# A change to a kernel

A Trainium2 kernel in raw Bass. Each change is traced through the code before it is run; then its result is given, and at the end why.

## The inputs

From the reference program:

~~~python
D_MODEL = 1024
BATCH = 1
SEQ = 2048
DEPTH = 1
GRID_W = 64
CTX_LEN = 256
ROPE_THETA = 10000.0
Q_BLOCK = 128
EPS = 1e-6
MLA_HEADS = 6
MLA_NOPE = 64
MLA_ROPE = 32
MLA_V = 64
MLA_Q_RANK = 256
MLA_KV_RANK = 128
GQA_HEADS = 6
GQA_KV_HEADS = 2
GQA_HEAD_DIM = 64
CONV_WIDTH = 256
D_FF = 4 * D_MODEL
MLA_OUT = MLA_HEADS * MLA_V
GQA_OUT = GQA_HEADS * GQA_HEAD_DIM
MIX_WIDTH = MLA_OUT + GQA_OUT + CONV_WIDTH
GQA_KV_W = GQA_KV_HEADS * GQA_HEAD_DIM
KV_COLS = MLA_KV_RANK + MLA_ROPE + 2 * GQA_KV_W
Q_COLS = MLA_Q_RANK + GQA_HEADS * GQA_HEAD_DIM
IN_COLS = KV_COLS + Q_COLS + 3 * CONV_WIDTH
ALPHA = (2.0 * DEPTH) ** 0.25
BETA = (8.0 * DEPTH) ** -0.25
N_MOD = 6
kernel_name = "hybrid_mla_gqa_shortconv_dit_trunk"
_drawn_inputs = setup_inputs
def setup_inputs(seed: int = 0) -> dict:
    key = jax.random.key(seed)
    ks = jax.random.split(key, 24)
    nrm = jax.random.normal
    f32 = jnp.float32
    d = D_MODEL
    return {
        "x": nrm(ks[0], (BATCH, SEQ, d), f32),
        "c": nrm(ks[1], (BATCH, d), f32),
        "ctx": nrm(ks[2], (BATCH, CTX_LEN, d), f32),
        "c_ctx": nrm(ks[3], (d,), f32),
        "w_ada": nrm(ks[4], (DEPTH, d, N_MOD * d), f32) * (0.5 * d ** -0.5),
        "b_ada": nrm(ks[5], (DEPTH, N_MOD * d), f32) * 0.01,
        "w_in": nrm(ks[6], (DEPTH, d, IN_COLS), f32) * d ** -0.5,
        "g_cq": 1.0 + 0.1 * nrm(ks[7], (DEPTH, MLA_Q_RANK), f32),
        "w_uq": nrm(ks[8], (DEPTH, MLA_Q_RANK, MLA_HEADS * (MLA_NOPE + MLA_ROPE)), f32) * MLA_Q_RANK ** -0.5,
        "g_ckv": 1.0 + 0.1 * nrm(ks[9], (DEPTH, MLA_KV_RANK), f32),
        "w_ukv": nrm(ks[10], (DEPTH, MLA_KV_RANK, MLA_HEADS * (MLA_NOPE + MLA_V)), f32) * MLA_KV_RANK ** -0.5,
        "g_qn": 1.0 + 0.1 * nrm(ks[11], (DEPTH, GQA_HEAD_DIM), f32),
        "g_kn": 1.0 + 0.1 * nrm(ks[12], (DEPTH, GQA_HEAD_DIM), f32),
        "w_conv": nrm(ks[13], (DEPTH, 3, CONV_WIDTH), f32) * 3.0 ** -0.5,
        "w_o": nrm(ks[14], (DEPTH, MIX_WIDTH, d), f32) * (BETA * MIX_WIDTH ** -0.5),
        "ln1_g": 1.0 + 0.1 * nrm(ks[15], (DEPTH, d), f32),
        "ln1_b": 0.02 * nrm(ks[16], (DEPTH, d), f32),
        "w_mlp1": nrm(ks[17], (DEPTH, d, D_FF), f32) * d ** -0.5,
        "w_mlp2": nrm(ks[18], (DEPTH, D_FF, d), f32) * (BETA * D_FF ** -0.5),
        "ln2_g": 1.0 + 0.1 * nrm(ks[19], (DEPTH, d), f32),
        "ln2_b": 0.02 * nrm(ks[20], (DEPTH, d), f32),
    }
def setup_inputs(seed=0):
    import zlib
    import numpy as np
    out = dict(_drawn_inputs(seed))
    spreads = {}
    factors = {'ctx': 8.0,
     'c_ctx': 8.0,
     'b_ada': 6.302,
     'g_cq': 8.0,
     'w_uq': 7.373,
     'g_ckv': 8.0,
     'g_qn': 8.0,
     'g_kn': 8.0,
     'ln1_b': 2.875,
     'ln2_b': 2.957}
    for name, (base, spread) in spreads.items():
        noise = np.random.default_rng([zlib.crc32(name.encode()), seed]).standard_normal(out[name].shape)
        drawn = base * np.exp(spread * noise) if base else spread * noise
        out[name] = __import__('jax').numpy.asarray(drawn.astype(out[name].dtype))
    for name, factor in factors.items():
        out[name] = (out[name] * factor).astype(out[name].dtype)
    return out
~~~

## The kernel

This version passes the check below. Parts that the changes do not touch are left out, as marked.

~~~python
from contextlib import ExitStack
import numpy as np
import concourse.bass as bass
from concourse import mybir
F32 = mybir.dt.float32
F32R = mybir.dt.float32r
ACT = mybir.ActivationFunctionType
ALU = mybir.AluOpType
AX = mybir.AxisListType
P = 128
D = 1024
T = 2048
CTX = 256
KEYS = CTX + T
KD = D // P
TT = T // P
CT = CTX // P
KT = KEYS // P
HM = 6
HG = 6
HKV = 2
DH = 64
NOPE, ROPE = 64, 32
# ... lines 24 to 30 left out
NCOL = O_CC + CW
BANKS = [(0, 416), (416, 384), (800, 512), (1312, 512)]
NORM = NCOL - 3 * CW - O_CKV
QB = 512
# ... lines 35 to 43 left out
def stage_modulate(nc, g, a):
    with ExitStack() as ctx:
        sb = lambda n, s, d=F32: ctx.enter_context(nc.sbuf_tensor(n, s, d))
        sem = lambda n: early_semaphore(nc, g, n)
        SLOTS = 4
# ... lines 49 to 51 left out
        rows = [sb(f"w_in_rows{i}", [P, NCOL]) for i in range(2)]
        en = sb("cond_e", [P, KD * 2])
        row_sb = sb("ada_rows", [2, NM])
        row_ps = ctx.enter_context(nc.psum_tensor("ada_row_ps", [2, NM], F32))
        ps = ctx.enter_context(nc.psum_tensor("ada_ps", [P, 512], F32))
        const_in, e_done, silu_step = sem("m_const_in"), sem("m_e"), sem("m_silu_step")
        w_in = [sem(f"m_w_in{s}") for s in range(SLOTS)]
# ... lines 59 to 61 left out
        w_hi_set, w_lo_set, xt_in = sem("m_w_hi"), sem("m_w_lo"), sem("m_xt_in")
# ... lines 63 to 141 left out
        sb = lambda n, s, d=F32: ctx.enter_context(nc.sbuf_tensor(n, s, d))
        ps = lambda n, s: ctx.enter_context(nc.psum_tensor(n, s, F32))
        sem = lambda n: early_semaphore(nc, g, "p_" + n)
# ... lines 145 to 188 left out
        def schedule(eng, split, work, out, in_halves=False, between=lambda: None):
# ... lines 190 to 448 left out
def stage_expand(nc, g, a):
    with ExitStack() as ctx:
        sb = lambda n, s, d=F32: ctx.enter_context(nc.sbuf_tensor("e_" + n, s, d))
        ps = lambda n, s: ctx.enter_context(nc.psum_tensor("e_" + n, s, F32))
        sem = lambda n: ctx.enter_context(nc.semaphore("e_" + n))
# ... lines 454 to 478 left out
        raw = lambda t: t.bitcast(F32)
# ... lines 480 to 595 left out
        def _(pe):
            pe.wait_ge(ckv_in[0], 32)
            def products(out, parts):
                for q, (sh, sl, mh, ml) in enumerate(parts):
                    for m, (x, y) in enumerate(((sh, mh), (sh, ml), (sl, mh))):
                        mm = nc.tensor.matmul(out, x, y, start=(q == 0 and m == 0), stop=(q == len(parts) - 1 and m == 2))
# ... lines 602 to 621 left out
            for b in range(NQB):
# ... lines 623 to 635 left out
                for t in range(b * VG, (b + 1) * VG) if b < NVG else ():
                    need(pe, v_set, t - 1)
                    k = slice(t * P, (t + 1) * P)
                    products(v_ps[:, t % 2, 0:HM * DH], [(ckv_hi[:, k], ckv_lo[:, k], ukv_hi[:, 384:], ukv_lo[:, 384:])]).then_inc(v_done, 1)
                    maxima(maxima_at(b, "v", t % VG))
            maxima(last_maxima)
BLK = 2 * QB
MAX_CHUNKS = [(k, min(QB, KEYS - k)) for k in range(0, KEYS, QB)]
MAX_ITEMS = [(s, k) for s in range(BLK // P) for k in range(len(MAX_CHUNKS))]
LOADS_G, LOADS_FIRST = 7, 4
def load_first_heads(eng, g, h, done):
    raw = lambda t: t.bitcast(F32)
    kv = h // (HG // HKV)
    rows, krows = slice(h * DH, (h + 1) * DH), slice(kv * DH, (kv + 1) * DH)
    for part in (slice(0, DH), slice(DH, P)):
        eng.dma_start(raw(g.gk_hh[part, :]), g.kg[0][krows]).then_inc(done, 16)
    for half, part in enumerate((slice(0, DH), slice(DH, P))):
        eng.dma_start(raw(g.gq_hl[part, :]), g.qg[half][rows]).then_inc(done, 16)
def load_heads(eng, g, h, done):
    raw = lambda t: t.bitcast(F32)
    kv = h // (HG // HKV)
    rows, krows = slice(h * DH, (h + 1) * DH), slice(kv * DH, (kv + 1) * DH)
    eng.dma_start(raw(g.gk_lo[0:DH, :]), g.kg[1][krows]).then_inc(done, 16)
    eng.dma_start(raw(g.gq_hm[0:DH, :]), g.qg[0][rows]).then_inc(done, 16)
    eng.dma_start(g.gv[:, :, :], g.vg[kv]).then_inc(done, 16)
# ... lines 661 to 669 stand in the diff
        PER_HEAD = 2 * NBLK
        NSB = HM * PER_HEAD
        BATCH = 6
        NBATCH = KT // BATCH
        NPF = 10
        DVE_STEPS = (9, 10, 11, 15, 16, 17)
        POOL_STEPS = (0, 1, 2, 3, 4, 5, 6, 7, 8, 12, 13, 14)
        NDA, NPA = len(DVE_STEPS) - 1, len(POOL_STEPS)
# ... lines 678 to 683 stand in the diff
        v = [sb("v0", [P, KT, DH]), g.gv]
        pf = [sb(f"pf{i}", [P, BLK]) for i in range(NPF)]
# ... lines 686 to 702 stand in the diff
        o_ps, t_ps = ps("o", [P, QB]), ps("t", [P, QB])
        CHUNKS, ITEMS = MAX_CHUNKS, MAX_ITEMS
        NI = len(ITEMS)
        QUOTA, AHEAD = (36, 36, 44, 44), 14
        upto = [NI]
        for b in range(NSB):
            upto.append(min(upto[-1] + QUOTA[b % PER_HEAD] + (AHEAD if b == 0 else 0), NI * NSB))
        done_by = lambda b, kt: upto[b] + (upto[b + 1] - upto[b]) * min(kt, KT - 1) // (KT - 1)
        items_of = lambda b, kt: range(done_by(b, kt), done_by(b, kt + 1))
# ... lines 712 to 717 stand in the diff
        mx_done, mx_read, col_set, row_done, row_set = (sem(n) for n in ("mx_done", "mx_read", "col_set", "row_done", "row_set"))
        added_d, added_p, acc_set = sem("added_d"), sem("added_p"), sem("acc_set")
        o_copied, den_done, rden_set, nrm_set, o_hi_set, o_lo_set, o_stored = (sem(n) for n in (
            "o_copied", "den_done", "rden_set", "nrm_set", "o_hi_set", "o_lo_set", "o_stored"))
        wa_in = sem("wa_in")
        cv_in = [sem(f"cv_in{i}") for i in range(2)]
        cv_step, cv_set, cv_stored = sem("cv_step"), sem("cv_set"), sem("cv_stored")
        ada_done, ada_set = sem("ada_done"), sem("ada_set")
        block = ctx.enter_context(nc.Block())
        raw = lambda t: t.bitcast(F32)
# ... lines 728 to 731 left out
        def _(sp):
            sp.dma_start(raw(mk_hi[NOPE:QK, :]), g.kpe[0]).then_inc(in_mh, 16)
            sp.dma_start(raw(mk_lo[NOPE:QK, :]), g.kpe[1]).then_inc(in_mh, 16)
            def load_m(h):
                rows = slice(h * NOPE, (h + 1) * NOPE)
                for part, (k, q, done) in enumerate(((mk_hi, mq_hi, in_mh), (mk_lo, mq_lo, in_ml))):
                    sp.dma_start(raw(k[0:NOPE, :]), g.kn[part][rows]).then_inc(done, 16)
                    sp.dma_start(raw(q[0:NOPE, :]), g.qn[part][rows]).then_inc(done, 16)
                    for r in range(2):
                        sp.dma_start(raw(q[NOPE + 16 * r:NOPE + 16 * (r + 1), :]), g.qr[part][r][h * 16:(h + 1) * 16]).then_inc(done, 16)
                sp.dma_start(v[0][:, :, :], g.vm[h]).then_inc(in_mv, 16)
            def load_wa(i):
                col = (M0 + MT * i) * P
                sp.dma_start(wa[:, :, :], a["w_ada"][:, col:col + MT * P].rearrange("(k p) c -> p k c", p=P)).then_inc(wa_in, 16)
            def load_part(n):
                (c, q), s = PARTS[n], n % 2
                first, last = q * CQ - 1, (q + 1) * CQ + 1
# ... lines 749 to 753 left out
            def store_part(n):
                c, q = PARTS[n]
                sp.wait_ge(cv_set, n + 1)
                for part, t in enumerate((c_hi, c_lo)):
                    tiles = slice(q * CQ // P, (q + 1) * CQ // P)
                    sp.dma_start(g.mix[part][tiles, :, 6 + c, :].rearrange("s p t -> p s t"), by_tile(raw(t[:, :]))).then_inc(cv_stored, 16)
            def store(b):
                h = head_of(b) + (0 if is_mla(b) else HM)
                row = slice((h % 2) * DH, (h % 2 + 1) * DH)
                sp.wait_ge(o_lo_set, b + 1)
                for part, t in enumerate((o_hi, o_lo)):
                    for half in range(2):
                        cols = cols_of(b, half)
                        tiles = slice(cols.start // P, cols.stop // P)
                        sp.dma_start(g.mix[part][tiles, row, h // 2, :].rearrange("s p t -> p s t"), by_tile(raw(t[half * DH:(half + 1) * DH, :]))).then_inc(o_stored, 16)
# ... lines 769 to 772 left out
            for b in range(NSB):
                i = head_of(b)
                if b % PER_HEAD == 0 and i:
                    sp.wait_ge(pv_done, NBATCH * b)
                    load_m(i)
                if b % PER_HEAD == NBLK and i + 1 < HM:
                    sp.wait_ge(pv_done, NBATCH * b)
                    load_first_heads(sp, g, i + 1, in_g)
                    load_heads(sp, g, i + 1, in_g)
                if b:
                    store(b - 1)
                if b - 1 in MOD_BLOCKS[:-1]:
                    n = MOD_BLOCKS.index(b - 1)
                    sp.wait_ge(ada_done, 2 * n + 1)
                    load_wa(n + 1)
                if b and part_in(b - 1) is not None:
                    n = part_in(b - 1)
                    store_part(n)
                    if n + 2 < len(PARTS):
# ... lines 792 to 802 stand in the diff
                return added_d, b * NDA + max(steps_of(b, DVE_STEPS, kt) - 1, 1)
            return added_p, b * NPA + max(steps_of(b, POOL_STEPS, kt) - 1, 1)
        @block.gpsimd
        def _(pool):
            nc.gpsimd.memset(cp[0][:, 0:1], 0.0).then_inc(cv_step, 1)
# ... lines 808 to 811 left out
            def conv(n, k):
                (c, q), s = PARTS[n], n % 2
                tap = lambda j: g.gcol[:, 3 + 3 * c + j:4 + 3 * c + j].to_broadcast([P, CQ])
# ... lines 815 to 839 left out
            for b in range(NSB):
                acc, n, part = acc_p[b % 2], 0, part_in(b)
                for j, kt in enumerate(POOL_STEPS):
                    if j == 0:
                        continue
                    pool.wait_ge(exped, b * KT + kt + 1)
# ... lines 846 to 852 left out
                    nc.gpsimd.tensor_tensor(acc[:, :], left[:, :], pf[(b * KT + kt) % NPF][:, :], ALU.add).then_inc(added_p, 1)
# ... lines 854 to 860 left out
        def _(act):
            def row(b):
                for r in range(2):
                    act.wait_ge(row_done, 2 * b + r + 1)
                    if is_mla(b):
                        nc.scalar.activation(mq_hi[QK:QK + 1, cols_of(b, r)], mx[r][QK:QK + 1, :], ACT.Copy).then_inc(row_set, 1)
                    else:
                        nc.scalar.activation(gq_hm[DH:DH + 1, cols_of(b, r)], mx[r][DH:DH + 1, :], ACT.Copy).then_inc(row_set, 1)
            def copy_o(b):
                act.wait_ge(pv_done, NBATCH * (b + 1))
                need(act, nrm_set, b)
                nc.scalar.activation(o_sb[:, :], o_ps[:, :], ACT.Copy).then_inc(o_copied, 1)
            def high(b):
                act.wait_ge(nrm_set, b + 1)
# ... lines 875 to 880 stand in the diff
                    n = b * KT + kt
                    act.wait_ge(scored, n + 1)
                    if n >= NPF:
                        act.wait_ge(pv_done, (n - NPF) // BATCH + 1)
                        act.wait_ge(*den_added(*divmod(n - NPF, KT)))
# ... lines 886 to 891 stand in the diff
            high(NSB - 1)
        @block.vector
        def _(dve):
            nc.vector.memset(raw(mcol[1][:, :, :]), 0.0).then_inc(consts, 1)
# ... lines 896 to 907 left out
            def den_add(b, kt):
# ... lines 909 to 912 left out
                dve.wait_ge(exped, b * KT + kt + 1)
# ... lines 914 to 920 left out
                nc.vector.tensor_tensor(acc[:, :], left[:, :], pf[(b * KT + kt) % NPF][:, :], ALU.add).then_inc(added_d, 1)
# ... lines 922 to 929 left out
            def low(b):
                dve.wait_ge(o_hi_set, b + 1)
                need(dve, o_stored, 64 * b)
                nc.vector.tensor_tensor(o_lo[:, :], o_nrm[:, :], o_hi[:, :], ALU.subtract).then_inc(o_lo_set, 1)
            columns(0)
            nc.vector.memset(raw(mcol[0][:, :, :]), 0.0)
            nc.vector.memset(raw(mk_hi[QK:QK + 1, :]), 1.0).then_inc(consts, 1)
            dve.wait_ge(consts, 2)
            for b in range(NSB):
                for kt in range(KT):
# ... lines 940 to 942 left out
                            columns(b + 1)
                    if kt == BATCH - 1 and b:
# ... lines 945 to 950 stand in the diff
                    if b in MOD_BLOCKS:
                        i = MOD_BLOCKS.index(b)
                    if b in MOD_BLOCKS and kt == ADA_COPY:
                        dve.wait_ge(ada_done, 2 * i + 1)
                        nc.vector.tensor_copy(ada_row[:, :], t_ps[:, :]).then_inc(ada_set, 1)
                    if b in MOD_BLOCKS and kt == ADA_ADD:
                        dve.wait_ge(ada_done, 2 * i + 2)
                        m = slice(M0 + i * MT, M0 + (i + 1) * MT)
                        nc.vector.tensor_tensor(g.mods[:, m, :], t_ps[:, 0:2 * MT].rearrange("p (m c) -> p m c", c=2),
                                                g.b_ada[:, m, None].to_broadcast([P, MT, 2]), ALU.add).then_inc(ada_set, 1)
            normalise(NSB - 1)
            low(NSB - 1)
            dve.wait_ge(ada_set, 2 * len(MOD_BLOCKS))
            nc.vector.tensor_scalar(g.mods[:, 32:40, :], g.mods[:, 32:40, :], 1.0, None, ALU.add).then_inc(ada_set, 1)
        @block.tensor
        def _(pe):
            def item(c):
# ... lines 968 to 970 left out
                for row in range(NSB):
                    if c in (upto[row], upto[row] + 1):
                        pe.wait_ge(row_set, 2 * row + c % 2 + 1)
# ... lines 974 to 978 left out
                first = (b % NBLK) * BLK + s * P
# ... lines 980 to 982 left out
            def lay_row(b):
                pe.wait_ge(col_set, b + 1)
                need(pe, mx_read, upto[b] - NI)
                for r in range(2):
                    for s in range(4):
                        mm = nc.tensor.matmul(mx[r][:, s * P:(s + 1) * P], mcol[0 if is_mla(b) else 1][:, 4 * r + s], g.minus_ident_r[:, :],
                                              start=True, stop=True)
                    mm.then_inc(row_done, 1)
            def scores(b, kt, half, beside):
# ... lines 992 to 1004 left out
                for m, (x, y) in enumerate(ops):
                    mm = nc.tensor.matmul(out, x, y, start=(m == 0), stop=(m == len(ops) - 1))
# ... lines 1007 to 1012 left out
            def values(b, kt):
# ... lines 1014 to 1019 left out
                for half in range(2):
                    mm = nc.tensor.matmul(o_ps[half * DH:(half + 1) * DH, :], v[0 if is_mla(b) else 1][:, kt], pf[n % NPF][:, half * QB:(half + 1) * QB],
# ... lines 1022 to 1024 left out
            def denominators(b):
                pe.wait_ge(added_p, NPA * (b + 1))
                need(pe, nrm_set, b)
                pe.wait_ge(ada_set, 2 * sum(1 for m in MOD_BLOCKS if m <= b))
                for half in range(2):
                    mm = nc.tensor.matmul(t_ps[half * DH:(half + 1) * DH, :], g.ones[:, 0:DH], acc_p[b % 2][:, half * QB:(half + 1) * QB],
                                          start=True, stop=True, skip_group_check=True)
                mm.then_inc(den_done, 1)
            def modulations(i):
                pe.wait_ge(wa_in, 16 * (i + 1))
                need(pe, nrm_set, MOD_BLOCKS[i])
                for k in range(KD):
                    mm = ada_strip(nc, g, t_ps, wa, k)
                mm.then_inc(ada_done, 1)
            def modulation_columns(i):
                pe.wait_ge(ada_set, 2 * i + 1)
                for c in range(MT):
                    mm = nc.tensor.matmul(t_ps[:, 2 * c:2 * c + 2], ada_row[:, c * P:(c + 1) * P], g.sel[:, :], start=True, stop=True)
                mm.then_inc(ada_done, 1)
            lay_row(0)
            for b in range(NSB):
                i = MOD_BLOCKS.index(b) if b in MOD_BLOCKS else None
                for kt in range(KT):
                    for half in range(2):
                        scores(b, kt, half, items_of(b, kt))
                    if i is not None and kt == ADA_TURN:
                        modulation_columns(i)
                    if kt == KT - 1 and b + 1 < NSB:
                        lay_row(b + 1)
                    if kt % BATCH == BATCH - 1:
                        if kt == BATCH - 1 and b:
                            denominators(b - 1)
                        for s in range(kt - BATCH + 1, kt + 1):
# ... lines 1058 to 1064 stand in the diff
                              start=True, stop=True)
    return mm
ORDER = (3, 5, 2, 4, 1, 7, 6)
LEFT = {1: ("11", "22", 1), 2: ("21", "22", 1), 3: ("11", None, 0), 4: ("22", None, 0), 5: ("11", "12", 1), 6: ("21", "11", -1), 7: ("12", "22", -1)}
RIGHT = {1: ("11", "22", 1), 2: ("11", None, 0), 3: ("12", "22", -1), 4: ("21", "11", -1), 5: ("22", None, 0), 6: ("11", "12", 1), 7: ("21", "22", 1)}
NP = len(ORDER)
SLOTS = 8
DIRECT = 3
SUMS = {side: [pos for pos, i in enumerate(ORDER) if table[i][1]] for side, table in (("left", LEFT), ("right", RIGHT))}
def slot_of(j):
    return (4 + j) % SLOTS
def plus(sign):
    return ALU.add if sign > 0 else ALU.subtract
def right_parts(u, i):
    quarter = {"11": u[0][:, 0:4], "21": u[0][:, 4:8], "12": u[1][:, 0:4], "22": u[1][:, 4:8]}
    first, second, sign = RIGHT[i]
    return quarter[first], quarter.get(second), sign
# ... lines 1082 to 1087 left out
def stage_mix(nc, g, a):
    with ExitStack() as ctx:
        sb = lambda n, s, d=F32: ctx.enter_context(nc.sbuf_tensor("o_" + n, s, d))
        ps = lambda n, s: ctx.enter_context(nc.psum_tensor("o_" + n, s, F32))
# ... lines 1092 to 1104 stand in the diff
        RING, SUM_RING = 3, 2
        ring_hi, ring_lo = ([sb(f"ring_{n}{e}", [P, 512], F32R)[:, :] for e in range(RING)] for n in ("hi", "lo"))
# ... lines 1107 to 1120 stand in the diff
        x1_stored = [sem(f"x1_stored{i}") for i in range(2)]
        uc_stored = [sem(f"uc_stored{e}") for e in range(RING)]
# ... lines 1123 to 1129 stand in the diff
                return None if pos < DIRECT else p * (NP - DIRECT) + pos - DIRECT
            return 4 * (NP - DIRECT) + (p - 4) * NP + pos
        def target(p, pos):
            use, j = ring_use(p, pos), p % 4
            if use is None:
                return by_tile(g.slot_hi[slot_of(pos)][:, j, :]), by_tile(g.slot_lo[slot_of(pos)][:, j, :])
            return by_tile(ring_hi[use % RING]), by_tile(ring_lo[use % RING])
        def target_free(eng, p, pos):
            use = ring_use(p, pos)
            if use is not None:
                need(eng, uc_stored[use % RING], 32 * (use // RING))
        sums_before = lambda p, pos: len(SUMS["right"]) * p + SUMS["right"].index(pos)
# ... lines 1142 to 1165 stand in the diff
                for pos in range(NP):
                    use = ring_use(p, pos)
                    if use is None:
                        continue
                    sp.wait_ge(lo_set, NP * p + pos + 1)
                    for part, at in enumerate((ring_hi, ring_lo)):
# ... lines 1172 to 1178 stand in the diff
                sp.dma_start(g.x1[t * P:(t + 1) * P, :], x1[s % 2]).then_inc(x1_stored[s % 2], 16)
            sp.wait_ge(cols_in, 16)
            sp.wait_ge(mlp_in, 32)
# ... lines 1182 to 1184 left out
            for i in range(2):
                sp.wait_ge(x1_stored[i], 16 * (TT // 2))
        @block.scalar
        def _(act):
            def load_x(s):
                t = TILE[s]
                if s >= 2:
                    act.wait_ge(y_read, s - 1)
# ... lines 1193 to 1201 stand in the diff
                need(act, lo_set, NP * (s // 2))
                for k in range(KD):
# ... lines 1204 to 1206 left out
            def highs(p):
                for pos, i in enumerate(ORDER):
                    first, second, sign = right_parts(u, i)
                    hi, lo = target(p, pos)
                    target_free(act, p, pos)
                    if second is None:
                        act.wait_ge(u_set, 2 * p + 2)
                    else:
                        act.wait_ge(sum_set, sums_before(p, pos) + 1)
                        first = total[sums_before(p, pos) % SUM_RING]
                    nc.scalar.activation(hi, first, ACT.Copy).then_inc(hi_set, 1)
            for s in range(TT):
                if s:
                    stream(s - 1)
                act.wait_ge(var_set, s + 1)
                nc.scalar.activation(rstd[:, :], var[:, :], ACT.Sqrt, scale=-2.0).then_inc(std_set, 1)
                if s + 2 < TT:
# ... lines 1224 to 1226 left out
            stream(TT - 1)
        @block.vector
        def _(dve):
            dve.wait_ge(cols_in, 16)
            nc.vector.tensor_tensor(u_cols[:, 0:KD], ln_cols[:, 0:KD], g.mods[:, 32:40, 0], ALU.mult)
# ... lines 1232 to 1240 stand in the diff
            def work(s):
                seen, at = [0], r[s % 2]
# ... lines 1243 to 1246 left out
                dve.wait_ge(y_done, s + 1)
# ... lines 1248 to 1252 left out
                nc.vector.scalar_tensor_tensor(out=at, in0=x[s % 2], scalar=ALPHA, in1=at, op0=ALU.mult, op1=ALU.add).then_inc(y_read, 1)
                dve.wait_ge(y_read, s + 1)
# ... lines 1255 to 1264 left out
                nc.vector.tensor_scalar(at, at, mv[:, 0:1], rstd[:, 0:1], ALU.subtract, ALU.mult).then_inc(normed, 1)
# ... lines 1266 to 1273 left out
            def lows(p):
                for pos, i in enumerate(ORDER):
                    first, second, sign = right_parts(u, i)
# ... lines 1277 to 1279 left out
                    if second is not None:
                        first = total[sums_before(p, pos) % SUM_RING]
                    nc.vector.tensor_tensor(lo, first, hi, ALU.subtract).then_inc(lo_set, 1)
# ... lines 1283 to 1287 left out
        def _(pool):
            def sums(p):
                for pos in SUMS["right"]:
                    first, second, sign = right_parts(u, ORDER[pos])
# ... lines 1292 to 1295 left out
                    nc.gpsimd.tensor_tensor(total[k % SUM_RING], first, second, plus(sign)).then_inc(sum_set, 1)
            pool.wait_ge(rows_in, 32)
            for s in range(TT):
                if s and (s - 1) % 2:
                    sums((s - 1) // 2)
        @block.tensor
# ... lines 1302 to 1316 stand in the diff
                pe.wait_ge(gate_step, 2)
                need(pe, u_set, s)
# ... lines 1319 to 1328 stand in the diff
        ps = lambda n, s: ctx.enter_context(nc.psum_tensor("f_" + n, s, F32))
        sem = lambda n: ctx.enter_context(nc.semaphore("f_" + n))
        raw = lambda t: t.bitcast(F32)
        flat = lambda t: t.rearrange("p c n -> p (c n)")
        sb = lambda n, s, d=F32: ctx.enter_context(nc.sbuf_tensor("f_" + n, s, d))
        slot_hi, slot_lo = g.slot_hi, g.slot_lo
        work, small = sb("work", [P, 12, 512]), g.cond_pad[:, :, :].rearrange("p k c -> p (k c)")[:, 0:144]
        with nc.sbuf_tensor("f_wx", [P, 2 * NP, 512], F32R) as wx:
# ... lines 1337 to 1340 left out
        bank = ps("bank", [P, 8, 512])
# ... lines 1342 to 1353 left out
        PRODS = [(hf, i) for hf in range(2) for i in ORDER2]
        CH = NQ // 2
# ... lines 1356 to 1413 left out
        LAST = len(PRODS) - 1
# ... lines 1415 to 1833 left out
        def _(pool):
# ... lines 1835 to 1855 left out
            def tail(n, pos):
                if n or pos not in SUMS["right"]:
                    return
                first, second, sign = right_parts(tail_u, ORDER[pos])
# ... lines 1860 to 1871 left out
        def _(pe):
            for n in range(PAIRS):
                hf, q = divmod(n, NQ)
                for pos in range(NP):
# ... lines 1876 to 1887 left out
                    for k in range(4):
                        for j, (w, x) in enumerate(((left, slot_hi), (left, slot_lo), (left_lo, slot_hi))):
                            mm = nc.tensor.matmul(by_pair(bank[:, m % 8, :]), w[:, k], x[s][:, :, k * P:(k + 1) * P], start=(k == 0 and j == 0), stop=(k == 3 and j == 2))
# ... lines 1891 to 1893 left out
            def two(pr, tt, s, f, start, stop):
                tok = slice(tt * P, (tt + 1) * P)
                for j, (x, y) in enumerate(((slot_hi, slot_hi), (slot_hi, slot_lo), (slot_lo, slot_hi))):
                    mm = nc.tensor.matmul(bank[:, 4 * (pr % 2) + tt, :], x[s][:, f, tok], y[s][:, 2 + f, :], start=(start and j == 0), stop=(stop and j == 2))
                return mm
            for pr in range(LAST):
# ... lines 1900 to 1904 left out
                for c in range(CH):
                    cc = pr * CH + c
                    pe.wait_ge(clo, 2 * cc + 2)
                    for f in range(2):
                        for tt in range(4):
# ... lines 1910 to 1916 left out
                            mm = two(pr, tt, chunk_slot(cc), f, c == 0 and f == 0, c == CH - 1 and f == 1)
# ... lines 1918 to 1929 left out
            for tt in range(4):
                for c in range(TOGETHER, CH):
                    cc = LAST * CH + c
                    pe.wait_ge(clo, 2 * cc + 2)
                    for f in range(2):
                        mm = two(LAST, tt, chunk_slot(cc), f, False, c == CH - 1 and f == 1)
                mm.then_inc(tt_done, 1)
def make_shared(nc, ctx, a):
    g = Shared()
    g.early = []
    sb = lambda n, s, d=F32: ctx.enter_context(nc.sbuf_tensor(n, s, d))
# ... lines 1941 to 1947 left out
    g.low = sb("low", [P, 4096], F32R)
# ... lines 1949 to 1958 left out
    g.qn, g.qr = dram("s_qn", [2, HM * NOPE, T]), dram("s_qr", [2, 2, HM * 16, T])
    g.kn = dram("s_kn", [2, HM * NOPE, KEYS])
    g.vm = dram("s_vm", [HM, P, KT, DH])
    g.mix = dram("s_mix", [2, TT, P, KD, P])
# ... lines 1963 to 1965 left out
    return g
STAGES = [stage_modulate, stage_project, stage_expand, stage_attend, stage_mix, stage_mlp]
# ... lines 1968 to 1973 stand in the diff
        for stage in stages or STAGES:
            if stage is stage_expand:
                w_in.close()
# ... lines 1977 to 1993 stand in the diff
    row, col = (t // 64).astype(np.float32), (t % 64).astype(np.float32)
    out = []
    for dim in (DH, ROPE):
        n = dim // 4
        inv = (np.float32(10000.0) ** (-np.arange(n, dtype=np.float32) / np.float32(n))).astype(np.float32)
        ang = np.concatenate([row[:, None] * inv, col[:, None] * inv], axis=-1)
        out += [np.cos(ang).astype(np.float32), np.sin(ang).astype(np.float32)]
    return out
def lay_out(x, c, ctx, c_ctx, w_ada, b_ada, w_in, g_cq, w_uq, g_ckv, w_ukv, g_qn, g_kn,
            w_conv, w_o, ln1_g, ln1_b, w_mlp1, w_mlp2, ln2_g, ln2_b):
    f = lambda t: np.ascontiguousarray(t)
    tiles = lambda t: f(t.reshape(-1, P, KD, P).transpose(0, 3, 2, 1))
# ... lines 2006 to 2041 left out
~~~

## The check

Each version is built for the chip and then run in the instruction-level simulator with its race detector on. The run must end, and the outputs must be finite and agree with the reference within bounds. A version can fail by a data race, a semaphore race, a deadlock, NaN or inf, wrong values, a read of memory that it has not written, or a refusal by the build. The simulator fills memory that was never written with NaN and refuses most reads of bytes that still belong to an earlier tile.

## Change 1, to the kernel above

~~~diff
--- before.py
+++ after.py
@@ -661,9 +661,38 @@
 def ada_strip(nc, g, out, w, k):
     strip = slice(32 * (k % 4), 32 * (k % 4) + 32)
     return nc.tensor.matmul(out[strip, :], g.cond_pad[:, k], w[:, k, :], start=(k < 4), stop=(k >= KD - 4), skip_group_check=True)
+def open_slots(nc, g):
+    g.heads.close()
+    sb = lambda n, s, d: g.ctx.enter_context(nc.sbuf_tensor(n, s, d))
+    front = sb("slots", [P, 14, 4, 512], F32R)
+    first, second = (g.low[:, 2048 * n:2048 * (n + 1)].rearrange("p (j n) -> p j n", j=4) for n in range(2))
+    f = [front[:, n] for n in range(14)]
+    g.slot_hi = f[0:4] + [first, f[9], f[10], f[8]]
+    g.slot_lo = f[4:8] + [f[11], f[12], f[13], second]
+    g.u = sb("stream", [P, 4, 512], F32)
+    flat = lambda t: t.rearrange("p c n -> p (c n)")
+    g.wo_hi, g.wo_lo = ([flat(t[k // 2][:, 2 * (k % 2):2 * (k % 2) + 2, :]) for k in range(KD)] for t in (g.slot_hi, g.slot_lo))
+    tiles = lambda t: t.rearrange("p c (k t) -> p (c k) t", t=P)
+    g.m_hi = [tiles(g.slot_hi[7][:, 2 * i:2 * i + 2, :]) for i in range(2)]
+    g.m_lo = [tiles(g.slot_lo[7][:, 2 * (1 - i):2 * (1 - i) + 2, :]) for i in range(2)]
+    sem = lambda n: g.ctx.enter_context(nc.semaphore("o_" + n))
+    g.w_in = [sem(f"w_in{i}") for i in range(len(g.rows))]
+    g.w_hi_set, g.w_lo_set, g.y_done = sem("w_hi_set"), sem("w_lo_set"), sem("y_done")
+    g.mix_in = [sem(f"mix_in{i}") for i in range(2)]
+def load_mix(eng, g, s):
+    for part, m in enumerate((g.m_hi, g.m_lo)):
+        eng.dma_start(m[s % 2].bitcast(F32), g.mix[part][MIX_TILES[s]]).then_inc(g.mix_in[s % 2], 16)
+def mix_row(nc, pe, g, y, s, k):
+    for n, (x_, w_) in enumerate(((g.m_hi, g.wo_hi), (g.m_hi, g.wo_lo), (g.m_lo, g.wo_hi))):
+        for half in range(2):
+            mm = nc.tensor.matmul(y[:, half, :], x_[s % 2][:, k], w_[k][:, half * 512:(half + 1) * 512],
+                                  start=(k == 0 and n == 0), stop=(k == KD - 1 and n == 2))
+    return mm
+MIX_TILES = [hf * 8 + half * 4 + j for hf in range(2) for j in range(4) for half in range(2)]
 def stage_attend(nc, g, a):
     with ExitStack() as ctx:
-        sb = lambda n, s, d=F32: ctx.enter_context(nc.sbuf_tensor("a_" + n, s, d))
+        mem = ctx.enter_context(ExitStack())
+        sb = lambda n, s, d=F32: mem.enter_context(nc.sbuf_tensor("a_" + n, s, d))
         ps = lambda n, s: ctx.enter_context(nc.psum_tensor("a_" + n, s, F32))
         sem = lambda n: ctx.enter_context(nc.semaphore("a_" + n))
         NBLK = T // BLK
@@ -678,6 +707,13 @@
         head_of = lambda b: b // PER_HEAD
         is_mla = lambda b: b % PER_HEAD >= NBLK
         cols_of = lambda b, half: slice((b % NBLK) * BLK + half * QB, (b % NBLK) * BLK + (half + 1) * QB)
+        M0, MT = 16, 4
+        MOD_BLOCKS = (0, 2, 4, 6, 8, 12, 16, 20)
+        wa, ada_row = sb("wa", [P, KD, MT * P]), sb("ada_row", [P, MT * P])
+        CQ = 512
+        cp = [sb(f"cp{i}", [P, CQ + 2]) for i in range(2)]
+        cb = [sb(f"cb{i}", [P, CQ]) for i in range(2)]
+        cy, ct = sb("cy", [P, CQ]), sb("ct", [P, CQ])
         mk_hi, mk_lo = sb("mk_hi", [QK + 1, KEYS], F32R), sb("mk_lo", [QK, KEYS], F32R)
         mq_hi, mq_lo = sb("mq_hi", [QK + 1, T], F32R), sb("mq_lo", [QK, T], F32R)
         gk_hh, gk_lo, gq_hl, gq_hm = g.gk_hh, g.gk_lo, g.gq_hl, g.gq_hm
@@ -686,17 +722,10 @@
         acc_d = [sb(f"acc_d{i}", [P, BLK]) for i in range(2)]
         acc_p = [sb(f"acc_p{i}", [P, BLK]) for i in range(2)]
         o_sb, o_nrm = sb("o_sb", [P, QB]), sb("o_nrm", [P, QB])
-        o_hi, o_lo = g.low[:, 2048:2560], g.low[:, 2560:3072]
+        o_hi, o_lo = sb("o_hi", [P, QB], F32R), sb("o_lo", [P, QB], F32R)
         QT = BLK // P
         mpart = g.mpart
         mcol = [by_tile(g.low[:, 0:1024]), by_tile(g.low[:, 1024:2048])]
-        M0, MT = 16, 4
-        MOD_BLOCKS = (0, 2, 4, 6, 8, 12, 16, 20)
-        wa, ada_row = sb("wa", [P, KD, MT * P]), sb("ada_row", [P, MT * P])
-        CQ = 512
-        cp = [sb(f"cp{i}", [P, CQ + 2]) for i in range(2)]
-        cb = [sb(f"cb{i}", [P, CQ]) for i in range(2)]
-        cy, ct = sb("cy", [P, CQ]), sb("ct", [P, CQ])
         c_hi, c_lo = g.low[:, 3072:3584], g.low[:, 3584:4096]
         sc = [ps(f"sc{i}", [P, BLK]) for i in range(2)]
         mx = [ps(f"mx{i}", [P, QB]) for i in range(2)]
@@ -712,6 +741,11 @@
         PARTS = [(c, q) for c in range(CW // P) for q in range(T // CQ)]
         part_in = lambda b: head_of(b) * NBLK + b % NBLK if is_mla(b) and head_of(b) * NBLK < len(PARTS) else None
         ADA_BATCH, ADA_COPY, ADA_TURN, ADA_ADD = 11, 12, 14, 15
+        mem.close()
+        open_slots(nc, g)
+        W_BLOCK, W_HIGHS, W_LOWS = NSB - 1, {3: 0, 4: 1, 6: 2, 7: 3, 13: 4, 14: 5, 15: 6, 16: 7}, {7: 0, 8: 1, 9: 2, 10: 3, 13: 4, 14: 5, 15: 6, 16: 7}
+        y0 = sc[0][:, :].rearrange("p (b n) -> p b n", b=2)
+        DEN_AT = 2
         consts = sem("consts")
         in_mh, in_ml, in_mv, in_g = sem("in_mh"), sem("in_ml"), sem("in_mv"), sem("in_g")
         scored, exped, pv_done = sem("scored"), sem("exped"), sem("pv_done")
@@ -792,11 +826,19 @@
                         load_part(n + 2)
                 if b == NSB - 2:
                     for k, row in enumerate(g.rows):
-                        sp.dma_start(row, a["w_o"][k * P:(k + 1) * P, :]).then_inc(in_g, 16)
+                        sp.dma_start(row, a["w_o"][k * P:(k + 1) * P, :]).then_inc(g.w_in[k], 16)
+            for k in range(len(g.rows), KD):
+                sp.wait_ge(g.w_lo_set, k - len(g.rows) + 1)
+                sp.dma_start(g.rows[k % len(g.rows)], a["w_o"][k * P:(k + 1) * P, :]).then_inc(g.w_in[k % len(g.rows)], 16)
+            sp.wait_ge(o_stored, 64 * (NSB - 1))
+            sp.wait_ge(cv_stored, 32 * len(PARTS))
+            load_mix(sp, g, 0)
+            sp.wait_ge(scored, NSB * KT)
+            load_mix(sp, g, 1)
             store(NSB - 1)
             sp.wait_ge(o_stored, 64 * NSB)
             sp.wait_ge(cv_stored, 32 * len(PARTS))
-            sp.wait_ge(in_g, 16 * (LOADS_G * (HM - 1) + len(g.rows)))
+            sp.wait_ge(in_g, 16 * LOADS_G * (HM - 1))
         steps_of = lambda b, steps, kt: sum(1 for s in steps if s <= kt)
         def den_added(b, kt):
             if kt in DVE_STEPS:
@@ -875,6 +917,11 @@
                 need(act, o_lo_set, b)
                 need(act, o_stored, 64 * b)
                 nc.scalar.activation(o_hi[:, :], o_nrm[:, :], ACT.Copy).then_inc(o_hi_set, 1)
+            def weight_high(k):
+                act.wait_ge(pv_done, NBATCH * (NSB - 2))
+                act.wait_ge(cv_set, len(PARTS))
+                act.wait_ge(g.w_in[k % len(g.rows)], 16 * (k // len(g.rows) + 1))
+                nc.scalar.activation(g.wo_hi[k], g.rows[k % len(g.rows)], ACT.Copy).then_inc(g.w_hi_set, 1)
             row(0)
             for b in range(NSB):
                 for kt in range(KT):
@@ -886,6 +933,8 @@
                     nc.scalar.activation(pf[n % NPF][:, :], sc[n % 2][:, :], ACT.Exp, scale=SCALES[0 if is_mla(b) else 1]).then_inc(exped, 1)
                     if kt == BATCH - 1 and b:
                         high(b - 1)
+                    if b == W_BLOCK and kt in W_HIGHS:
+                        weight_high(W_HIGHS[kt])
                 if b + 1 < NSB:
                     row(b + 1)
                 copy_o(b)
@@ -945,6 +994,10 @@
                         normalise(b - 1)
                     if kt == BATCH and b:
                         low(b - 1)
+                    if b == W_BLOCK and kt in W_LOWS:
+                        k = W_LOWS[kt]
+                        dve.wait_ge(g.w_hi_set, k + 1)
+                        nc.vector.tensor_tensor(g.wo_lo[k], g.rows[k % len(g.rows)], g.wo_hi[k], ALU.subtract).then_inc(g.w_lo_set, 1)
                     if kt in (11, 17):
                         for s in (kt - 2, kt - 1, kt):
                             den_add(b, s)
@@ -1058,7 +1111,14 @@
                             values(b, s)
                         if i is not None and kt == ADA_BATCH:
                             modulations(i)
-            denominators(NSB - 1)
+            pe.wait_ge(g.mix_in[0], 32)
+            pe.wait_ge(exped, NSB * KT)
+            for k in range(KD):
+                pe.wait_ge(g.w_lo_set, k + 1)
+                mm = mix_row(nc, pe, g, y0, 0, k)
+                if k == DEN_AT:
+                    denominators(NSB - 1)
+            mm.then_inc(g.y_done, 1)
 def gate_row(nc, pe, g, ps_pair, m0):
     for k in range(KD):
         mm = nc.tensor.matmul(ps_pair[:, k * P:(k + 1) * P], g.mods[:, m0 + k, 0:1].to_broadcast([P, P]), g.ident[:, :],
@@ -1092,13 +1152,6 @@
         sem = lambda n: ctx.enter_context(nc.semaphore("o_" + n))
         raw = lambda t: t.bitcast(F32)
         flat = lambda t: t.rearrange("p c n -> p (c n)")
-        stage = g.rows
-        N = len(stage)
-        wo_hi = [flat(g.slot_hi[k // 2][:, 2 * (k % 2):2 * (k % 2) + 2, :]) for k in range(KD)]
-        wo_lo = [flat(g.slot_lo[k // 2][:, 2 * (k % 2):2 * (k % 2) + 2, :]) for k in range(KD)]
-        tiles = lambda t: t.rearrange("p c (k t) -> p (c k) t", t=P)
-        m_hi = [tiles(g.slot_hi[7][:, 2 * i:2 * i + 2, :]) for i in range(2)]
-        m_lo = [tiles(g.slot_lo[7][:, 2 * i:2 * i + 2, :]) for i in range(2)]
         x, r, x1 = ([sb(f"{n}{i}", [P, D])[:, :] for i in range(2)] for n in ("x", "r", "x1"))
         gate, ln_g, ln_b = (sb(n, [P, D])[:, :] for n in ("gate", "ln_g", "ln_b"))
         u = stream_tiles(g)
@@ -1107,14 +1160,11 @@
         total = [by_tile(sb(f"total{e}", [P, 512])[:, :]) for e in range(SUM_RING)]
         ln_cols, u_cols = sb("ln_cols", [P, 2 * KD]), sb("u_cols", [P, 2 * KD])
         stats, mv, var, rstd, tmp = sb("stats", [P, 2, 6]), sb("mv", [P, 2]), sb("var", [P, 1]), sb("rstd", [P, 1]), sb("tmp", [P, 1])
+        y = [ps(f"y{i}", [P, 2, 512]) for i in range(2)]
         t_x = ps("t_x", [P, 2, 512])
-        y = [ps(f"y{i}", [P, 2, 512]) for i in range(2)]
         rows_in, cols_in, gate_step, cols_set = sem("rows_in"), sem("cols_in"), sem("gate_step"), sem("cols_set")
-        w_in = [sem(f"w_in{i}") for i in range(N)]
-        w_hi_set, w_lo_set = sem("w_hi_set"), sem("w_lo_set")
-        mix_in = [sem(f"mix_in{i}") for i in range(2)]
         x_in = [sem(f"x_in{i}") for i in range(2)]
-        y_done, y_read = sem("y_done"), sem("y_read")
+        y_done, y_read = g.y_done, sem("y_read")
         step, var_set, std_set, normed, scaled, x1_set = (sem(n) for n in ("step", "var_set", "std_set", "normed", "scaled", "x1_set"))
         x_turned, u_set = sem("x_turned"), sem("u_set")
         sum_set, hi_set, lo_set = sem("sum_set"), sem("hi_set"), sem("lo_set")
@@ -1123,7 +1173,7 @@
         mlp_in = sem("mlp_in")
         block = ctx.enter_context(nc.Block())
         STEPS = 6
-        TILE = [hf * 8 + half * 4 + j for hf in range(2) for j in range(4) for half in range(2)]
+        TILE = MIX_TILES
         PAIRS = len(TILE) // 2 - 1
         def ring_use(p, pos):
             if p < 4:
@@ -1142,24 +1192,9 @@
         summed_lows = lambda k: NP * (k // len(SUMS["right"])) + SUMS["right"][k % len(SUMS["right"])] + 1
         @block.sync
         def _(sp):
-            def load_m(s):
-                t = TILE[s]
-                if s >= 2:
-                    sp.wait_ge(y_done, s - 1)
-                for part, m in enumerate((m_hi, m_lo)):
-                    sp.dma_start(raw(m[s % 2]), g.mix[part][t]).then_inc(mix_in[s % 2], 16)
-            load_m(0)
             sp.dma_start(ln_cols[:, :], a["ln1_cols"]).then_inc(cols_in, 16)
-            load_m(1)
-            for k in range(KD):
-                if k >= N:
-                    sp.wait_ge(w_lo_set, k - N + 1)
-                    sp.dma_start(stage[k % N], a["w_o"][k * P:(k + 1) * P, :]).then_inc(w_in[k % N], 16)
-                else:
-                    sp.sem_inc(w_in[k], 16)
             for row, name in ((ln_g, "ln1_g"), (ln_b, "ln1_b")):
                 sp.dma_start(row, a[name]).then_inc(rows_in, 16)
-            sp.wait_ge(w_lo_set, KD)
             for q in range(2):
                 sp.dma_start(g.raw[:, q], a["w1"][q]).then_inc(mlp_in, 16)
             def store_sums(p):
@@ -1172,7 +1207,8 @@
                         sp.dma_start(g.uc[p // 4, pos, part][:, p % 4, :], raw(at[use % RING])).then_inc(uc_stored[use % RING], 16)
             for s, t in enumerate(TILE):
                 if s + 2 < TT:
-                    load_m(s + 2)
+                    sp.wait_ge(y_done, s + 1)
+                    load_mix(sp, g, s + 2)
                 if s and s % 2 == 0:
                     store_sums(s // 2 - 1)
                 sp.wait_ge(x1_set, s + 1)
@@ -1193,9 +1229,6 @@
                 act.dma_start(x[s % 2], a["x"][t * P:(t + 1) * P, :]).then_inc(x_in[s % 2], 16)
             load_x(0)
             load_x(1)
-            for k in range(KD):
-                act.wait_ge(w_in[k % N], 16 * (k // N + 1))
-                nc.scalar.activation(wo_hi[k], stage[k % N], ACT.Copy).then_inc(w_hi_set, 1)
             act.wait_ge(cols_set, 2)
             def stream(s):
                 act.wait_ge(x_turned, s + 1)
@@ -1232,9 +1265,6 @@
             nc.vector.tensor_tensor(u_cols[:, KD:2 * KD], ln_cols[:, KD:2 * KD], g.mods[:, 32:40, 0], ALU.mult).then_inc(cols_set, 1)
             dve.wait_ge(cols_set, 1)
             nc.vector.tensor_tensor(u_cols[:, KD:2 * KD], u_cols[:, KD:2 * KD], g.mods[:, 24:32, 0], ALU.add).then_inc(cols_set, 1)
-            for k in range(KD):
-                dve.wait_ge(w_hi_set, k + 1)
-                nc.vector.tensor_tensor(wo_lo[k], stage[k % N], wo_hi[k], ALU.subtract).then_inc(w_lo_set, 1)
             dve.wait_ge(gate_step, 1)
             nc.vector.tensor_copy(gate, t_x[:, :, :].rearrange("p b n -> p (b n)")).then_inc(gate_step, 1)
             dve.wait_ge(gate_step, 2)
@@ -1302,15 +1332,10 @@
         def _(pe):
             gate_row(nc, pe, g, t_x[:, :, :].rearrange("p b n -> p (b n)"), 16).then_inc(gate_step, 1)
             def work(s):
-                pe.wait_ge(mix_in[s % 2], 32 * (s // 2 + 1))
+                pe.wait_ge(g.mix_in[s % 2], 32 * (s // 2 + 1))
                 need(pe, y_read, s - 1)
                 for k in range(KD):
-                    if s == 0:
-                        pe.wait_ge(w_lo_set, k + 1)
-                    for n, (x_, w_) in enumerate(((m_hi, wo_hi), (m_hi, wo_lo), (m_lo, wo_hi))):
-                        for half in range(2):
-                            mm = nc.tensor.matmul(y[s % 2][:, half, :], x_[s % 2][:, k], w_[k][:, half * 512:(half + 1) * 512],
-                                                  start=(k == 0 and n == 0), stop=(k == KD - 1 and n == 2))
+                    mm = mix_row(nc, pe, g, y[s % 2], s, k)
                 mm.then_inc(y_done, 1)
             def turn(s):
                 pe.wait_ge(normed, s + 1)
@@ -1319,10 +1344,9 @@
                 for k in range(KD):
                     mm = nc.tensor.transpose(t_x[:, k // 4, (k % 4) * P:(k % 4 + 1) * P], r[s % 2][:, k * P:(k + 1) * P], g.ident[:, :])
                 mm.then_inc(x_turned, 1)
-            for s in range(TT):
+            for s in range(1, TT):
                 work(s)
-                if s:
-                    turn(s - 1)
+                turn(s - 1)
             turn(TT - 1)
 def stage_mlp(nc, g, a):
     with ExitStack() as ctx:
@@ -1968,6 +1992,7 @@
 def build(nc, a, stages=None):
     with ExitStack() as ctx:
         g = make_shared(nc, ctx, a)
+        g.ctx = ctx
         w_in = ctx.enter_context(ExitStack())
         g.w_hi, g.w_lo = (w_in.enter_context(nc.sbuf_tensor(f"win_{part}", [P, KD, NCOL], F32R)) for part in ("hi", "lo"))
         g.xt = [w_in.enter_context(nc.sbuf_tensor(f"xt{i}", [P, KD, P], F32)) for i in range(2)]
@@ -1977,17 +2002,10 @@
                 g.raw_rows = ctx.enter_context(nc.sbuf_tensor("raw_rows", [P, 4, D], F32))
                 g.rows = [g.raw_rows[:, i, :] for i in range(4)]
                 g.raw = g.raw_rows[:, :, :].rearrange("p (q r) n -> p q (r n)", q=2).rearrange("p q (k f) -> p q k f", k=KD)
-                heads = ctx.enter_context(ExitStack())
-                sb = lambda n, s, d=F32R: heads.enter_context(nc.sbuf_tensor("h_" + n, s, d))
+                g.heads = ctx.enter_context(ExitStack())
+                sb = lambda n, s, d=F32R: g.heads.enter_context(nc.sbuf_tensor("h_" + n, s, d))
                 g.gk_hh, g.gk_lo, g.gq_hl, g.gq_hm = sb("gk_hh", [P, KEYS]), sb("gk_lo", [DH + 1, KEYS]), sb("gq_hl", [P, T]), sb("gq_hm", [DH + 1, T])
                 g.gv, g.mpart = sb("gv", [P, KT, DH], F32), [sb(f"mpart{i}", [P, BLK // P, len(MAX_CHUNKS)], F32) for i in range(2)]
-            if stage is stage_mix:
-                heads.close()
-                sb = lambda n, s, d=F32R: ctx.enter_context(nc.sbuf_tensor(n, s, d))
-                high, low = sb("slot_hi", [P, SLOTS - 2, 4, 512]), sb("slot_lo", [P, SLOTS, 4, 512])
-                g.slot_hi = [g.low[:, 2048 * n:2048 * (n + 1)].rearrange("p (j n) -> p j n", j=4) for n in range(2)] + [high[:, n] for n in range(SLOTS - 2)]
-                g.slot_lo = [low[:, n] for n in range(SLOTS)]
-                g.u = sb("stream", [P, 4, 512], F32)
             stage(nc, g, a)
 def rope_tables():
     t = np.arange(T)
~~~

### Trace

1. Hunks in order.
 - New helpers: `open_slots` closes `g.heads`, then allocates `slots` (14 × 8192 B), `stream`, and the semaphores `w_in`, `w_hi_set`, `w_lo_set`, `y_done`, `mix_in`. Also new are `load_mix`, `mix_row` and `MIX_TILES`.
 - `stage_attend` puts its SBUF in `mem`.
 - `wa`, `ada_row`, `cp`, `cb`, `cy`, `ct` move ahead of `mk_hi`.
 - `o_hi`, `o_lo` leave `g.low`.
 - `mem.close()` and `open_slots` run before the instructions are written; `y0` views `sc[0]`.
 - SP: w_o rows signal `g.w_in`; rows 4 to 7, `load_mix(0)` and `load_mix(1)` are added; the last `in_g` wait shrinks.
 - ACT and DVE: weight highs and lows in block 23.
 - PE: tile 0's product, with `denominators(23)` after k = 2.
 - `stage_mix`: the weight split, the first two loads and `work(0)` go; `y` is allocated before `t_x`.
 - `build`: `g.ctx` and `g.heads`; the old slot allocation goes.

2. Layout, in bytes from the base of heads. gk_hh 0–9216, gk_lo –18432, gq_hl –26624, gq_hm –34816, gv –39424, mpart –39744. Then wa –56128, ada_row –58176, cp –62312, cb –66432, cy –68480, ct –70528, mk_hi –79744, mk_lo –88960, mq_hi –97152, mq_lo –105344, v0 –109952, pf –150912, acc_d and acc_p –167296, o_sb and o_nrm –171392, o_hi and o_lo –175488. Of the new slots, wo_hi (f0–f3) takes 0–32768, wo_lo (f4–f7) 32768–65536, m_hi[0] 65536–69632 and m_hi[1] 69632–73728. m_lo[0] is low columns 3072–4095, m_lo[1] is 2048–3071.

3. Space. Attend now needs 175488 + raw_rows 16384 + low 16384 = 208256 B plus the small shared tensors. Is that too much against 208 KiB? The MLP stage holds slots and stream 122880 + raw_rows 16384 + low 16384 + work 24576 + wx 28672 = 208896 B plus the same shared tensors. That is more, and it belongs to the version that passed, so attend fits under the same ceiling.

4. Do the wo_hi writes hit gk or gq while these are read? GQA blocks are b % 4 < 2, the last being 21. Early maximum items: upto[20] = 54 + 800 = 854, upto[21] = 890, upto[22] = 926, upto[23] = 960 after capping. Block 21's items 840–879 end inside block 20, and block 23 runs none. `act.wait_ge(pv_done, NBATCH * (NSB - 2))` is 66, all values of blocks 0–21. Matmuls complete in program order, by the Trainium skill's page on TensorE, so all GQA scores are done too.

5. wo_lo covers the end of gq_hm, then gv, mpart, wa, ada_row, cp and most of cb. gv's last reader is block 21's values. wa and ada_row are last read in block 20. The conv parts number 8, the last in block 15, and `act.wait_ge(cv_set, len(PARTS))` covers the Pool reads. DVE inherits both through `dve.wait_ge(g.w_hi_set, k + 1)`. mpart feeds `columns(23)` in block 22; the omitted lines hold its body. Its `col_set` goes to `lay_row(23)`, then `row_set`, scores of block 23, ACT's `scored` wait, and `w_hi_set` 2 before wo_lo[1] is written. A chain orders it.

6. Mix loads. m_hi[0] covers the end of cb1, cy and most of ct, and m_lo[0] covers c_hi and c_lo. `sp.wait_ge(cv_stored, 32 * len(PARTS))` comes first. m_hi[1] covers the end of ct and mk_hi up to 73728, which block 23's scores read; `sp.wait_ge(scored, NSB * KT)` precedes that load. m_lo[1] covers the old home of o_hi and o_lo, now at 171392 and above, so `store(22)` and block 23's `high` do not touch it. mq, pf, acc and v0 lie under slots that attend never writes.

7. DRAM. Tiles 0 and 4 are loaded. Block 23 writes tiles 8–15 only, and blocks 0–22 are stored by `o_stored` 64 × 23, exactly the number issued by then. The k = 6, 7 columns come with `cv_stored`. Nothing that is read remains unwritten.

8. Weight rows. Rows 0–3 are loaded in SP's iteration 22, each on its own semaphore. Row 4 waits `w_lo_set` 1 and brings `w_in[0]` to 32; row 7 waits 4. ACT waits 16 for k < 4 and 32 after. The second DMA on a semaphore is issued after the first was consumed, so no mixed count arises.

9. Can the waits form a ring? In block 23 ACT does highs 0 to 3 at kt 3, 4, 6, 7, and DVE lows 0 to 3 at kt 7 to 10. SP's reloads need only these lows, after `store(22)`, whose low is at DVE kt 6. ACT high 4 at kt 13 needs row 4, which needs DVE kt 7. DVE at kt 13 needs ACT kt 13; ACT there needs scores and Pool's den add of kt 3. At kt 16 it needs kt 6, again Pool. DVE's later den adds hold none of ACT's steps in this block. At kt 5, `denominators(22)` on PE needs only Pool's adds, then normalise and `high(22)` follow.

10. The tail. PE waits `mix_in[0]` 32, which SP reaches after lows 0–3 and the old stores. Then k = 0, 1, 2 and `denominators(23)`, giving `den_done` for `normalise(23)`, `high(23)`, `low(23)`, and SP's `store(23)`. Lows 4–7 lie inside DVE's loop, ahead of `normalise(23)`, so k = 3..7 does not wait on the tail. `copy_o(23)` needs `pv_done` 72, issued earlier. No ring.

11. PSUM. sc0 takes banks 0–1, sc1 2–3, mx 4–5, o 6, t 7. `pe.wait_ge(exped, NSB * KT)` ends every ACT read of sc[0] before y0 is written. During y0's group other engines read banks 6 and 7 only; the denominators' start clears bank 7. In mix, y is now allocated first, so y[0] is banks 0–1 again and holds the product; t_x moves to 4–5, apart from it.

12. Mix stage counts. `y_done` enters as 1. DVE's `y_done` s + 1 is met for s = 0. `work(1)` waits `mix_in[1]` 32, which `load_mix(1)` raises even across the block end. `load_mix(s + 2)` waits s + 1, so slot 0 is reloaded after tile 0's product. PE runs work 1, turn 0 … work 15, turn 14, turn 15, the old order less `work(0)`. Direct targets are slots 4, 5, 6 (low's first half, f9, f10; f11–f13), disjoint from the weights and m. g.raw is refilled in a later block than the last low, which PE itself waited for.

13. `in_g`: 4 + 3 loads for five heads is 16 × 7 × 5, matching the new wait, as w_o rows left that semaphore. Operands: ACT copies fp32 to F32R and DVE subtracts in SBUF, over 128 partitions on both sides. m views are [P, 8, 128], equal to a mix tile.

14. Remaining doubt: instructions use handles of tensors closed before they were written. Addresses are fixed at allocation; the printed lines show no check against it, and the close order is last in, first out (mem, then heads). New semaphores are taken before attend's own, so they do not mingle.

15. Weighing: no fault was found. The riskiest access is `load_mix(1)` over mk_hi, closed by `sp.wait_ge(scored, NSB * KT)`; next is y0 over sc[0], closed by the `exped` wait. What remains is a builder objection to closed tensors or an omitted line using the old names. The forecast is a pass.

Verdict before the run: it passes the check (chance of passing: 84 in 100).

### Result

The version read memory that it had not written, or went out of bounds.

~~~text
RuntimeError: Attempt to read data for psum tensor o_y0 (id: 18) accessed memory that's potentially conflicting with
  - a_sc0 (line 696, 
~~~

## Trying a fix

The message, cut after `a_sc0 (line 696, `, refuses a read of `o_y0` (id 18) because its bytes belong to `a_sc0`; line 696 is attend's `ps` lambda. The change's `y0 = sc[0][:, :].rearrange(...)` writes tile 0's product into banks 0–1 through `a_sc0`. That tensor then closes with attend. In `stage_mix`, `y = [ps(f"y{i}", ...)]` puts a new `o_y0` over those banks, but `work(0)` is gone, so DVE's read after `y_done` 1 finds nothing written under that name. Equal addresses, step 11's argument, are not enough. One tensor can stay open from attend's scores through mix, but must close before the MLP's eight-bank `bank`. Giving `sc[0]` its own stack, with mix reusing the view, supplies this. The printed SBUF handovers already use `slots` and `low` throughout.

~~~diff
--- before.py
+++ after.py
@@ -728,5 +728,6 @@
         mcol = [by_tile(g.low[:, 0:1024]), by_tile(g.low[:, 1024:2048])]
         c_hi, c_lo = g.low[:, 3072:3584], g.low[:, 3584:4096]
-        sc = [ps(f"sc{i}", [P, BLK]) for i in range(2)]
+        g.sc_mem = g.ctx.enter_context(ExitStack())
+        sc = [g.sc_mem.enter_context(nc.psum_tensor("a_sc0", [P, BLK], F32)), ps("sc1", [P, BLK])]
         mx = [ps(f"mx{i}", [P, QB]) for i in range(2)]
         o_ps, t_ps = ps("o", [P, QB]), ps("t", [P, QB])
@@ -745,5 +746,5 @@
         open_slots(nc, g)
         W_BLOCK, W_HIGHS, W_LOWS = NSB - 1, {3: 0, 4: 1, 6: 2, 7: 3, 13: 4, 14: 5, 15: 6, 16: 7}, {7: 0, 8: 1, 9: 2, 10: 3, 13: 4, 14: 5, 15: 6, 16: 7}
-        y0 = sc[0][:, :].rearrange("p (b n) -> p b n", b=2)
+        y0 = g.y0 = sc[0][:, :].rearrange("p (b n) -> p b n", b=2)
         DEN_AT = 2
         consts = sem("consts")
@@ -1161,5 +1162,6 @@
         ln_cols, u_cols = sb("ln_cols", [P, 2 * KD]), sb("u_cols", [P, 2 * KD])
         stats, mv, var, rstd, tmp = sb("stats", [P, 2, 6]), sb("mv", [P, 2]), sb("var", [P, 1]), sb("rstd", [P, 1]), sb("tmp", [P, 1])
-        y = [ps(f"y{i}", [P, 2, 512]) for i in range(2)]
+        ctx.callback(g.sc_mem.close)
+        y = [g.y0, ps("y1", [P, 2, 512])]
         t_x = ps("t_x", [P, 2, 512])
         rows_in, cols_in, gate_step, cols_set = sem("rows_in"), sem("cols_in"), sem("gate_step"), sem("cols_set")
~~~

Tile 0's product is now written and read through one tensor. It is allocated ahead of attend's other PSUM tensors and freed after mix's `y1` and `t_x`, so nesting holds: mix uses banks 0–5, and the MLP again finds all eight free. The view has the old [P, 2, 512] shape, though left-out lines that index `y` now meet a view instead of a tensor. A later fault may have been hidden, but the counts traced through mix agree, so a pass is likely. Chance of passing: 83 in 100.

The patched version passed the check.

The run bears out the ownership cause and the handover of tile 0's product; the patched version was not run on a chip. The patch only quiets the check: by the printed code the product is written to and read from the same banks in the same order as before, and one allocation now holds these banks from attend's scores to mix's end. It adds no wait and gives up no part of the change, and by bank numbers the product keeps its place. The DVE read of `y` itself stands in left-out lines, so naming that reader was likely, not shown.

## Why change 1 failed

The deciding rule comes from the stated check and the message: most reads are refused while their bytes still belong to an earlier tensor. Before the change the product for s = 0 was computed inside `stage_mix`, by `work(0)`, so one `y` was both written and read there and that product did not pass from one allocation to another.

On a chip the failing version should be unharmed, by the code (not run): the banks coincide, `t_x` comes after both `y` tensors, and `y_done` orders the read after the product.

The trace in hindsight. Step 11 went wrong: "In mix, y is now allocated first, so y[0] is banks 0–1 again and holds the product". The banks do coincide, and the message confirms the overlap. That matching bytes are enough was assumed without a check.

Step 14 raised closed handles but asked only whether instructions may use them, not who owns the bytes after the name changes. Step 12 had the other half, "less `work(0)`", and did not ask which write under mix's own `y` precedes the first read.

Step 15 repeated the omission: it called y0 over sc[0] closed by the `exped` wait, which orders ACT's reads but says nothing of the handover to mix, and its list of what remains leaves that out. Step 6 is also loose where it puts `acc` and all of `pf` under the new slots: by step 2's numbers the slots end at 114688 and the stream at 122880, so `acc` and most of `pf` lie above both, which is harmless. Step 9 is loose in "needs only Pool's adds": `denominators` also waits for `nrm_set` and `ada_set`, whose counts for block 22 are reached before block 23, so no ring follows.

The recounted numbers of steps 4, 8, 12 and 13 hold. The weights and mix tiles kept across stages in SBUF use one set of handles, and the patched version passes with it.

To carry over. When a change parts a result's producer from its consumer, check that the consumer reads it through the same allocation; the bytes of a new tensor at the same address count as unwritten for most reads in this check until they are written through it, even if address and semaphores match.
